# A change to a kernel

A Trainium2 kernel in Tile. Each change is traced through the code before it is run; then its result is given, and at the end why.

## The inputs

From the reference program:

~~~python
D_MODEL = 2048
BATCH = 1
SEQ = 512
DEPTH = 1
D_MIX = D_MODEL
GLA_HEADS = 4
GLA_DK = 64
GLA_DV = 128
GLA_GATE_RANK = 16
GLA_GATE_NORMALIZER = 16.0
HGRN_HEADS = 4
HGRN_DK = 128
HGRN_DV = 128
MLA_HEADS = 8
MLA_Q_RANK = 512
MLA_KV_RANK = 512
MLA_NOPE = 128
MLA_ROPE = 64
MLA_DV = 128
ROPE_THETA = 10000.0
D_FF = -(-8 * D_MODEL // (3 * 256)) * 256
CHUNK = 64
Q_BLOCK = 128
EPS = 1e-6
IN_SIZES = (
    GLA_HEADS * GLA_DK,
    GLA_HEADS * GLA_DK,
    GLA_HEADS * GLA_DV,
    GLA_GATE_RANK,
    GLA_HEADS * GLA_DV,
    HGRN_HEADS * HGRN_DK,
    HGRN_HEADS * HGRN_DK,
    HGRN_HEADS * HGRN_DV,
    HGRN_HEADS * HGRN_DV,
    MLA_Q_RANK,
    MLA_KV_RANK,
    MLA_ROPE,
)
D_IN = sum(IN_SIZES)
kernel_name = "hybrid_gla_hgrn2_mla_sandwich_trunk"
_first_inputs = setup_inputs
_narrow_inputs = setup_inputs
~~~

The reference program's inputs, by name, type and shape:

~~~text
x: float32 [1, 512, 2048]
positions: int32 [1, 512]
attn_pre_norm: float32 [1, 2048]
w_in: float32 [1, 2048, 4688]
gla_gate_w2: float32 [1, 16, 256]
gla_gate_b: float32 [1, 256]
gla_out_norm: float32 [1, 128]
hgrn_lb_logits: float32 [1, 512]
hgrn_out_norm: float32 [1, 128]
mla_q_norm: float32 [1, 512]
mla_wq_b: float32 [1, 512, 1536]
mla_kv_norm: float32 [1, 512]
mla_wkv_b: float32 [1, 512, 2048]
mla_out_norm: float32 [1, 1024]
w_out: float32 [1, 2048, 2048]
attn_post_norm: float32 [1, 2048]
ffn_pre_norm: float32 [1, 2048]
w_gate: float32 [1, 2048, 5632]
w_up: float32 [1, 2048, 5632]
w_down: float32 [1, 5632, 2048]
ffn_post_norm: float32 [1, 2048]
~~~

## The kernel

This version passes the check below. Parts that the changes do not touch are left out, as marked.

~~~python
from contextlib import ExitStack
import numpy as np
import concourse.bass as bass
import concourse.tile as tile
from concourse import mybir
F32 = mybir.dt.float32
F32R = mybir.dt.float32r
I32 = mybir.dt.int32
U8 = mybir.dt.uint8
AF = mybir.ActivationFunctionType
ALU = mybir.AluOpType
PSUM = bass.MemoryType.PSUM
P = 128
S = 512
D = 2048
KT = D // P
DFF = 5632
FT = DFF // P
EPS = 1e-6
NTT = S // P
NU = 62
NMIX = 15
NEXT = 22
NR = 3
NHU = 30
NEA = 8
NPRE = 24
NUNIT = FT
NLAST = 6
LOGEXP = "natural_log_exp_and_others"
NPOOL = 16
NWARM = 8
LEVELS = (64, 32, 16, 8, 4, 2, 1)
O_GQ, O_GK, O_GV, O_GLOW, O_GOUT = 0, 256, 512, 1024, 1040
O_HQ, O_HF, O_HI, O_HOUT = 1552, 2064, 2576, 3088
O_QC, O_KVC, O_KPE = 3600, 4112, 4624
C_PRE, C_POST, C_FFN = 0, 16, 32
C_MQ, C_MKV, C_MO = 48, 52, 56
C_GO, C_HO, C_LB, C_GB = 64, 65, 66, 70
C_INVF, C_SGN = 72, 73
NCC = 74
TWO_PI = 2.0 * np.pi
M23 = float(1.5 * 2 ** 23)
M34 = float(1.5 * 2 ** 34)
def _bits12(v):
    m, e = np.frexp(v)
    return float(np.ldexp(np.floor(m * 4096.0), e - 12))
# ... lines 48 to 50 left out
class Net:
    def __init__(self, tc, t, out):
        self.tc = tc
        self.nc = tc.nc
        self.t = t
        self.out = out
        self.uid = 0
    def nm(self, s):
        self.uid += 1
        return f"{s}{self.uid}"
    def u(self, dt=F32):
        return self.U.tile([P, 512], dt, tag="u", name=self.nm("u"))
    def mx(self, dt=F32):
        return self.M.tile([P, 512], dt, tag="m", name=self.nm("m"))
    def sm(self, n=4, dt=F32):
        return self.C.tile([P, 8], dt, tag="small", name=self.nm("sm"), bufs=20)[:, :n]
    def acc(self):
        return self.PA.tile([P, 512], F32, tag="acc", name=self.nm("acc"))
    def aux(self):
        return self.PX.tile([P, 512], F32, tag="aux", name=self.nm("aux"))
    def hp(self, off=40000):
        return self.tc.high_priority(off)
    def wload(self, src, n=1024):
        st = self.R.tile([P, 1024], F32, tag="ws", name=self.nm("ws"), bufs=NR)[:, :n]
        self.nc.sync.dma_start(st, src)
        return st
    def whi(self, st, n=1024):
        h = self.R.tile([P, 1024], F32R, tag="wh", name=self.nm("wh"), bufs=NR)[:, :n]
        self.nc.scalar.activation(h, st, AF.Copy)
        return h
    def wlo(self, st, h, n=1024, pool=0):
        nc = self.nc
        lo = self.R.tile([P, 1024], F32R, tag="wl", name=self.nm("wl"), bufs=NR)[:, :n]
        d = n - pool
        nc.vector.tensor_tensor(lo[:, :d], st[:, :d], h[:, :d], op=ALU.subtract)
        if pool:
            nc.gpsimd.tensor_tensor(lo[:, d:], st[:, d:], h[:, d:], op=ALU.subtract)
        return lo
    def wsplit(self, src, n=1024):
        with self.hp():
            st = self.wload(src, n)
            h = self.whi(st, n)
            return h, self.wlo(st, h, n)
    def mm3(self, ps, ah, al, bh, bl, start, stop):
        mm = self.nc.tensor.matmul
        mm(ps, lhsT=ah, rhs=bh, start=start, stop=False)
        mm(ps, lhsT=ah, rhs=bl, start=False, stop=False)
        mm(ps, lhsT=al, rhs=bh, start=False, stop=stop)
    def split(self, src, hi=None, lo=None, alloc=None):
        alloc = alloc or self.u
        hi = alloc(F32R) if hi is None else hi
        lo = alloc(F32R) if lo is None else lo
        self.nc.scalar.activation(hi, src, AF.Copy)
        self.nc.vector.tensor_tensor(lo, src, hi, op=ALU.subtract)
        return hi, lo
    def gemm_fm(self, w, blk, xs, evac, ps=None):
        nk = len(xs)
        ps = ps or [self.acc(), self.acc()]
# ... lines 109 to 116 left out
        with self.hp():
            for c in range(2):
                evac(c, ps[c])
    def gemm_tm(self, w, blk, xs, evac):
        nk = len(xs)
        ps = [self.acc() for _ in range(NTT)]
# ... lines 123 to 132 left out
        with self.hp():
            for tt in range(NTT):
                evac(tt, ps[tt])
    def rstd(self, ss, n, cols, eng=None):
        nc = self.nc
        eng = eng or nc.vector
        v = self.sm(cols)
        nc.vector.tensor_scalar(v, ss, 1.0 / n, EPS, op0=ALU.mult, op1=ALU.add)
        ii = self.sm(cols, I32)
        nc.vector.tensor_scalar(ii, v.bitcast(I32), 1, None, op0=ALU.logical_shift_right)
        y = self.sm(cols)
        nc.vector.tensor_scalar(y.bitcast(I32), ii, -1.0, 1597463007.0,
                                op0=ALU.mult, op1=ALU.add)
        w = self.sm(cols)
        eng.tensor_scalar(v, v, -0.5, None, op0=ALU.mult)
        for _ in range(3):
            eng.tensor_tensor(w, y, y, op=ALU.mult)
            eng.tensor_tensor(w, w, v, op=ALU.mult)
            if eng is nc.vector:
                eng.scalar_tensor_tensor(y, w, 1.5, y, op0=ALU.add, op1=ALU.mult)
            else:
                eng.tensor_scalar(w, w, 1.5, None, op0=ALU.add)
                eng.tensor_tensor(y, y, w, op=ALU.mult)
        return y
    def colsum(self, sqs, ps=None):
        ps = self.aux()[:, :NTT] if ps is None else ps
        for tt in range(NTT):
            for i, sq in enumerate(sqs):
                self.nc.tensor.matmul(ps[:, tt:tt + 1], lhsT=sq[:, tt * P:(tt + 1) * P],
                                      rhs=self.one, start=i == 0, stop=i == len(sqs) - 1)
        return ps
    def bcast(self, r):
        ps = self.aux()
        for tt in range(NTT):
            self.nc.tensor.matmul(ps[:, tt * P:(tt + 1) * P],
                                  lhsT=r[:, tt:tt + 1].broadcast_to([P, P]),
                                  rhs=self.ident, start=True, stop=True)
        return ps
    def colrms(self, sqs, n):
        return self.rstd(self.colsum(sqs), n, NTT)
    def run(self, ctx):
        tc, nc, t = self.tc, self.nc, self.t
        E = ctx.enter_context
        self.C = E(tc.tile_pool(name="cst", bufs=1))
        self.R = E(tc.tile_pool(name="ring", bufs=1))
        self.U = E(tc.tile_pool(name="uni", bufs=NU))
        self.PA = E(tc.tile_pool(name="pacc", bufs=4, space=PSUM))
        self.PX = E(tc.tile_pool(name="paux", bufs=4, space=PSUM))
        nc.scalar.preload_act_table_set(LOGEXP)
        self.consts()
        with tc.tile_pool(name="mix", bufs=NMIX) as self.M:
            c = lambda shape, dt, name: self.M.tile(shape, dt, name=name, bufs=1)
            self.rmask = c([P, 512], F32, "rmask")
            self.causal = c([P, 640], F32, "causal")
            self.w2 = c([P, 256], F32, "w2")
            self.rbx = c([P, 512], F32, "rbx")
            self.kph = c([P, 512], F32R, "kph")
            self.kpl = c([P, 512], F32R, "kpl")
            self.mixer()
        with tc.tile_pool(name="ec", bufs=1, reuse_waits="tile") as self.EC:
            self.wout()
        with tc.tile_pool(name="ext", bufs=NEXT, reuse_waits="tile") as self.M:
            self.down()
    def consts(self):
        nc, t = self.nc, self.t
        c = lambda shape, dt, name: self.C.tile(shape, dt, name=name)
        self.col = c([P, NCC], F32, "col")
        with self.hp():
            nc.sync.dma_start(self.col, t["cols"])
        self.ident = c([P, P], F32, "ident")
        self.one = c([P, 1], F32, "one")
        nc.gpsimd.memset(self.one, 1.0)
        self.lmask = c([P, 7 * 64], U8, "lmask")
    def g(self, i):
        return self.col[:, i:i + 1]
    def load_xk(self, k):
        nc, t = self.nc, self.t
        with self.hp():
            st = self.mx()
            nc.sync.dma_start(st, t["xT"][k])
            xh, xl = self.u(F32R), self.u(F32R)
            nc.scalar.activation(xh, st, AF.Copy, scale=self.g(C_PRE + k))
            nc.vector.scalar_tensor_tensor(xl, st, self.g(C_PRE + k), xh,
                                           op0=ALU.mult, op1=ALU.subtract)
            self.x.append((xh, xl))
        if k == 0:
            self.xss = st
            nc.scalar.activation(st, st, AF.Square)
        else:
            nc.scalar.activation(st, st, AF.Square)
            (nc.vector if k % 2 else nc.gpsimd).tensor_tensor(self.xss, self.xss, st, op=ALU.add)
    def wfirst(self, src):
        nc = self.nc
        r = [self.R.tile([P, 1024], dt, tag=tag, name=self.nm(tag), bufs=NR)
             for dt, tag in ((F32, "ws"), (F32R, "wh"), (F32R, "wl"))]
        for k in range(4):
            st, h, lo = (v[:, k * 256:(k + 1) * 256] for v in r)
            if k == 0:
                self.load_xk(0)
            with self.hp():
                nc.sync.dma_start(st, src[:, k * 256:(k + 1) * 256])
                nc.scalar.activation(h, st, AF.Copy)
                nc.vector.tensor_tensor(lo, st, h, op=ALU.subtract)
            if k:
                self.load_xk(k)
        return r[1], r[2]
    def first_blocks(self, w, evac):
# ... lines 240 to 246 left out
        ps = [[self.acc(), self.acc()] for _ in range(2)]
# ... lines 248 to 263 left out
        self.rx = self.C.tile([P, NTT], F32, name="rx")
# ... lines 265 to 278 left out
        wf, wt = t["wf"], t["wt"]
        def scaled(dst, fn=None, mul=None):
            def ev(c, ps):
                o = self.u()
                dst.append(o)
                if mul is None:
                    nc.vector.tensor_tensor(o, ps, self.rbx, op=ALU.mult)
                else:
                    nc.vector.scalar_tensor_tensor(o, ps, mul, self.rbx,
                                                   op0=ALU.mult, op1=ALU.mult)
                if fn is not None:
                    nc.scalar.activation(o, o, fn)
            return ev
        def tokmaj(dst, fn=AF.Copy):
            def ev(tt, ps):
                o = self.u()
                dst.append(o)
                nc.scalar.activation(o, ps, fn, scale=self.rx[:, tt:tt + 1])
            return ev
        hf, hq, hi, gk, gq, gv, qc, kvc = ([] for _ in range(8))
# ... lines 299 to 305 left out
        done = []
        def hgrn(h):
            k, b = self.hgrn_prep(h, hf[h])
            yield
            yield from self.gla_group(hq[h], k, b, 1.0, [(hi, h, 0, P, 4 + h)], done)
        def gla(p):
            b = self.gla_prep(p, kpe)
            yield
            yield from self.gla_group(gq[p], gk[p], b, 1.0 / 16.0,
                                      [(gv, 2 * p, 0, 64, 2 * p),
                                       (gv, 2 * p + 1, 64, 128, 2 * p + 1)], done)
        def weave(*gens):
            gens = list(gens)
            while gens:
                for g in list(gens):
                    if next(g, 0) == 0:
                        gens.remove(g)
# ... lines 323 to 350 left out
        def finish():
            for idx, o, r in done:
                sg = gates[2 + idx // 4]
                hs = slice(idx % 4 * P, (idx % 4 + 1) * P)
                for c in range(NTT):
                    cs = slice(c * P, (c + 1) * P)
                    nc.vector.scalar_tensor_tensor(o[:, cs], o[:, cs], r[:, c:c + 1],
                                                   sg[c][:, hs], op0=ALU.mult, op1=ALU.mult)
                y[idx] = o
# ... lines 360 to 366 left out
    def prep_lb(self):
        nc = self.nc
        lg = self.col[:, C_LB:C_LB + 4]
        c = lambda n: self.C.tile([P, 4], F32, name=n)
# ... lines 371 to 381 left out
        nc.vector.tensor_scalar(self.lbn, self.lba, -1.0, None, op0=ALU.mult)
    def softlog(self, src, bias=0.0):
        nc = self.nc
        l = self.mx()
        nc.scalar.activation(l, src, AF.Abs, bias=bias)
        nc.scalar.activation(l, l, AF.Exp, scale=-1.0)
        nc.scalar.activation(l, l, AF.Ln, bias=1.0)
        return l
    def scan(self, lg):
        b = self.mx()
        self.nc.vector.tensor_tensor_scan(b, self.rmask, lg, 0.0, op0=ALU.mult, op1=ALU.add)
        return b
    def hgrn_prep(self, h, x):
        nc = self.nc
        l = self.softlog(x)
        nc.vector.scalar_tensor_tensor(x, x, 0.0, l, op0=ALU.min, op1=ALU.subtract)
        nc.vector.tensor_scalar(x, x, self.lbc[:, h:h + 1], None, op0=ALU.add)
        l2 = self.softlog(x, self.lbn[:, h:h + 1])
        nc.vector.scalar_tensor_tensor(l, x, self.lba[:, h:h + 1], l2, op0=ALU.max, op1=ALU.add)
        b = self.scan(l)
        nc.scalar.activation(x, l, AF.Exp)
        nc.vector.tensor_scalar(x, x, -1.0, 1.0, op0=ALU.mult, op1=ALU.add)
        return x, b
    def low80(self):
        nc, t = self.nc, self.t
        ps = self.acc()
# ... lines 408 to 417 left out
    def gla_prep(self, p, low):
        nc = self.nc
        ps = self.aux()
        nc.tensor.matmul(ps, lhsT=self.w2[64:80, p * P:(p + 1) * P], rhs=low[64:80, :],
                         start=True, stop=True)
        z = self.mx()
        nc.scalar.activation(z, ps, AF.Identity, bias=self.g(C_GB + p))
        l = self.softlog(z)
        nc.vector.scalar_tensor_tensor(z, z, 0.0, l, op0=ALU.min, op1=ALU.subtract)
        return self.scan(z)
    def gla_group(self, q, k, b, esc, heads, done):
        nc = self.nc
        mm = nc.tensor.matmul
        nh = len(heads)
        A = []
# ... lines 433 to 445 left out
        for li, s in enumerate(LEVELS):
# ... lines 447 to 481 left out
            else:
                qt = self.M.tile([P, 256], F32, tag="qt", name=self.nm("qt"), bufs=4)
# ... lines 484 to 511 left out
        ps = self.aux()
# ... lines 513 to 516 left out
        ps = self.aux()
# ... lines 518 to 521 left out
        st = self.mx()
# ... lines 523 to 529 left out
        ss = self.sm(NTT * nh)
        for hi, (v, vh, p0, p1, idx) in enumerate(heads):
# ... lines 532 to 548 left out
        for hi, (idx, o) in enumerate(res):
            done.append((idx, o, rs[:, hi * NTT:(hi + 1) * NTT]))
    def rope_tables(self):
# ... lines 552 to 554 left out
        V = nc.vector
# ... lines 556 to 572 left out
    def rope(self, x, p1, y):
        nc = self.nc
        xs = self.mx()
        for b in range(0, p1, 64):
            nc.scalar.copy(xs[b:b + 32], x[b + 32:b + 64])
            nc.scalar.copy(xs[b + 32:b + 64], x[b:b + 32])
        nc.gpsimd.tensor_tensor(xs[:p1], xs[:p1], self.sinT[:p1], op=ALU.mult)
        nc.vector.tensor_tensor(y[:p1], x[:p1], self.cosT[:p1], op=ALU.mult)
        nc.vector.tensor_tensor(y[:p1], y[:p1], xs[:p1], op=ALU.add)
    def rope_k(self, low):
        nc = self.nc
        y = self.mx()
        self.rope(low, 64, y)
        nc.scalar.copy(y[64:128], y[0:64])
        self.split(y, self.kph, self.kpl)
# ... lines 588 to 597 left out
        ps = self.bcast(self.colrms(sqs[:1], 512))
        for i, x in enumerate(xs):
            nc.vector.scalar_tensor_tensor(x, x, self.g(c0 + i), ps, op0=ALU.mult, op1=ALU.mult)
    def mla(self, qn, kvn, y):
        nc, t = self.nc, self.t
        mm = nc.tensor.matmul
        scale = (128 + 64) ** -0.5
        ssum = self.u()
        hd = {}
# ... lines 607 to 610 left out
                def ev_v(tt, ps):
                    o = self.u()
                    nc.scalar.copy(o, ps)
                    v.append(o)
# ... lines 615 to 675 left out
        def transp(s, nk):
            pt = self.aux()
            for c in range(0, nk, P):
                nc.tensor.transpose(pt[:, c:c + P], s[:, c:c + P], self.ident)
            pT = self.mx()
            nc.scalar.copy(pT[:, :nk], pt[:, :nk])
            return pT
# ... lines 683 to 712 left out
        NUN = 8 * NTT
# ... lines 714 to 732 left out
        self.ssum = ssum
    def wout_chunk(self, y, b, kc, ps, ts=slice(0, S)):
        wh, wl = self.wsplit(self.t["wo"][b, kc])
        for k4 in range(4):
            k = kc * 4 + k4
            yh, yl = y[k]
            for c in range(2):
                sl = slice(k4 * 256 + c * P, k4 * 256 + (c + 1) * P)
                self.mm3(ps[c][:, ts], wh[:, sl], wl[:, sl], yh[:, ts], yl[:, ts],
                         k % 8 == 0, k % 8 == 7)
# ... lines 743 to 760 left out
    def wout(self):
        tc, nc = self.tc, self.nc
        p2 = self.wps2
        self.ms = []
        with ExitStack() as ea:
            self.M = ea.enter_context(tc.tile_pool(name="ea", bufs=NEA, reuse_waits="tile"))
            with self.hp():
                for b in range(2):
                    for c in range(2):
                        m, q = self.u(), self.mx()
                        nc.scalar.copy(m, self.wps[b][c])
                        nc.vector.tensor_copy(q, p2[b][c])
                        self.ms.append(m)
                        p2[b][c] = q
            with tc.manual_schedule(engines={mybir.EngineType.PE, mybir.EngineType.DVE,
                                             mybir.EngineType.Activation, mybir.EngineType.Pool}):
                self.bridge(p2, ea)
    def ev(self):
        return self.EC.tile([P, 256], F32, tag="ev", name=self.nm("ev"), bufs=5)
    def gv(self):
        return self.EC.tile([P, 512], F32, tag="g", name=self.nm("g"), bufs=4)
    def bridge(self, q01, ea):
        tc, nc, t, y = self.tc, self.nc, self.t, self.y
        H = (slice(0, 256), slice(256, 512))
        tt_ = nc.vector.tensor_tensor
        x2d, hd, pcd = t["x2d"], t["hd"], t["pcd"]
        ss = self.C.tile([P, 16], F32, name="ss2")
        mss = self.mx()
        ps, rs, sqs = {}, {}, {}
        pre_, post, cur = {}, {}, [0]
        hq = lambda: self.M.tile([P, 256], F32, tag="hq", name=self.nm("hq"), bufs=12)
        rm = [self.EC.tile([P, 256], F32, name=f"rm{i}") for i in range(2)]
        r2 = [self.EC.tile([P, 256], F32, name=f"r2{i}") for i in range(2)]
        def at(d, i, f, *args):
            d.setdefault(i, []).append((f, args))
        def ocolsum():
            rs["o"] = self.colsum([self.ssum])
        def orstd():
            rs["o"] = self.rstd(rs["o"], 1024, NTT)
        def obcast():
            rs["o"] = self.bcast(rs["o"])
        def ocopy():
            self.rbm = self.u()
            nc.scalar.copy(self.rbm, rs["o"])
        def ofix(k):
            m, q = self.ms[k], q01[k // 2][k % 2]
            nc.gpsimd.tensor_tensor(q, q, self.rbm, op=ALU.mult)
            nc.gpsimd.tensor_tensor(m, m, q, op=ALU.add)
            sq = mss if k == 0 else q
            nc.scalar.activation(sq, m, AF.Square)
            if k:
                nc.gpsimd.tensor_tensor(mss, mss, sq, op=ALU.add)
        def wout_mm(b, kc, hf):
            def f(wh, wl):
                if kc % 2 == 0:
                    al = self.aux if kc else self.acc
                    ps[b, hf, kc // 2] = al()[:, :256], al()[:, :256]
                p = ps[b, hf, kc // 2]
                for k4 in range(4):
                    k = kc * 4 + k4
                    yh, yl = y[k]
                    for c in range(2):
                        sl = slice(k4 * 256 + c * P, k4 * 256 + (c + 1) * P)
                        self.mm3(p[c], wh[:, sl], wl[:, sl], yh[:, H[hf]], yl[:, H[hf]],
                                 k % 8 == 0, k % 8 == 7)
            return f
        def evac(b, hf):
            if hf == 0:
                self.ms += [self.u(), self.u()]
            m = [self.ms[2 * b + c][:, H[hf]] for c in range(2)]
            for c in range(2):
                tt_(m[c], ps[b, hf, 1][c], self.rbm[:, H[hf]], op=ALU.mult)
            for c in range(2):
                tt_(m[c], m[c], ps[b, hf, 0][c], op=ALU.add)
            sqs[b, hf] = []
            for c in range(2):
                sq = hq()
                nc.scalar.activation(sq, self.ms[2 * b + c][:, H[hf]], AF.Square)
                if b < 7:
                    nc.gpsimd.tensor_tensor(mss[:, H[hf]], mss[:, H[hf]], sq, op=ALU.add)
                sqs[b, hf].append(sq)
        def colsum(hf):
            p = self.aux()
            for i in range(2):
                tt = 2 * hf + i
                ws = [mss[:, tt * P:(tt + 1) * P]]
                ws += [q[:, i * P:(i + 1) * P] for q in sqs[7, hf]]
                for j, wq in enumerate(ws):
                    nc.tensor.matmul(p[:, i:i + 1], lhsT=wq, rhs=self.one,
                                     start=j == 0, stop=j == len(ws) - 1)
            rs[hf] = p[:, :2]
        def rstd(hf):
            rs[hf] = self.rstd(rs[hf], D, 2)
        def bcast(hf):
            p = self.aux()
            for i in range(2):
                nc.tensor.matmul(p[:, i * P:(i + 1) * P],
                                 lhsT=rs[hf][:, i:i + 1].broadcast_to([P, P]),
                                 rhs=self.ident, start=True, stop=True)
            rs[hf] = p[:, :256]
        def rcopy(dst, hf):
            nc.scalar.copy(dst[hf], rs[hf])
        xr = {}
        def xload(hf, k):
            xr[k] = hq()
            nc.sync.dma_start(xr[k], t["xT"][k][:, H[hf]])
        def xk(hf, k):
            m, x = self.ms[k][:, H[hf]], xr.pop(k)
            nc.vector.scalar_tensor_tensor(m, m, self.g(C_POST + k), rm[hf],
                                           op0=ALU.mult, op1=ALU.mult)
            nc.gpsimd.tensor_tensor(m, x, m, op=ALU.add)
        trp = {}
        def tr(kq, tt):
            p = trp[kq, tt] = self.aux()
            for k4 in range(4):
                nc.tensor.transpose(p[:, k4 * P:(k4 + 1) * P],
                                    self.ms[kq * 4 + k4][:, tt * P:(tt + 1) * P], self.ident)
        def trout(kq, tt):
            p = trp.pop((kq, tt))
            o, q = self.mx(), self.mx()
            nc.scalar.copy(o, p)
            nc.sync.dma_start(x2d[tt, kq], o)
            nc.scalar.activation(q, o, AF.Square, accum_out=ss[:, 4 * tt + kq:4 * tt + kq + 1])
        def rstd2(hf):
            r = self.sm(2)
            nc.vector.reduce_sum(r, ss[:, 8 * hf:8 * hf + 8].rearrange("p (t k) -> p t k", t=2),
                                 axis=mybir.AxisListType.X)
            rs[hf] = self.rstd(r, D, 2)
        A = {n: [None] * 8 for n in ("A11", "A12", "A22", "S1", "S2", "S3", "S4")}
        def asplit(n, k, x):
            a = A[n][k] = self.u(F32R)
            nc.scalar.activation(a[:, :256], x, AF.Copy)
            at(pre_, cur[0] + 1, tt_, a[:, 256:], x, a[:, :256], ALU.subtract)
        def uk(hf, k):
            m = self.ms[k][:, H[hf]]
            nc.vector.scalar_tensor_tensor(m, m, self.g(C_FFN + k), r2[hf],
                                           op0=ALU.mult, op1=ALU.mult)
            if hf == 0:
                asplit(("A11", "A12")[k // 8], k % 8, m)
# ... lines 900 to 920 left out
        def tmp():
            return self.EB.tile([P, 1024], F32, tag="wt", name=self.nm("wt"), bufs=4)
        def tdiff(u, o, a, b):
            d = un[u]
            d[o] = tmp()
            tt_(d[o], d[a], d[b], op=ALU.subtract)
        def early(u, n):
            if n < 3:
                un[u][SRC[n]] = self.wload(wgu[u, n - 1])
            elif n == 6:
                tdiff(u, "t2", "22", "t1")
            elif n == 7:
                tdiff(u, "t3", "22", "12")
            elif n == 3:
                tdiff(u, "t4", "t2", "21")
        def raws(u):
# ... lines 937 to 939 left out
            for q in (2, 3):
                st = self.EB.tile([P, 1024], F32, tag="wsx", name=self.nm("wsx"), bufs=3)
# ... lines 942 to 948 left out
        SRC = {1: "11", 2: "21", 6: "t2", 7: "t3", 5: "t1", 3: "22", 4: "t4"}
        KIND = {1: "A11", 2: "A12", 3: "S4", 4: "A22", 5: "S1", 6: "S2", 7: "S3"}
        def prod(u, n, pre):
            def f(wh, wl):
                cnt[0] += 1
                p = (self.acc if pre or cnt[0] % 2 else self.aux)()[:, :256]
                for k in range(8):
                    a, c = A[KIND[n]][k], slice(k * P, (k + 1) * P)
                    self.mm3(p, wh[:, c], wl[:, c], a[:, :256], a[:, 256:], k == 0, k == 7)
                un[u][n] = p
            return f
# ... lines 960 to 989 left out
        def hout(u):
            d = un[u]
            tt_(d["v"], d["v"], d["g"], op=ALU.mult)
            nc.sync.dma_start(hd[u], d["v"])
            un[u] = None
        items = [(lambda b=b, kc=kc: self.wload(t["wo"][b, kc]), wout_mm(b, kc, hf), 256)
                 for hf in range(2) for b in range(2, 8) for kc in range(4)]
        NB = 24
# ... lines 998 to 1001 left out
        for k in range(4):
            at(pre_, 5 + 2 * k, ofix, k)
        for hf in range(2):
            o = hf * NB
            for b in range(2, 8):
                at(pre_, o + 4 * (b - 2) + 5, evac, b, hf)
            z = o + NB
            at(post, z + 1, colsum, hf)
            at(pre_, z + 3, rstd, hf)
            at(post, z + 4, bcast, hf)
            at(pre_, z + 6, rcopy, rm, hf)
            for k in range(KT):
                at(pre_, z + 4 + k // 2, xload, hf, k)
                at(pre_, z + 6 + k // 2, xk, hf, k)
            for kq in range(4):
                for tt in range(2):
                    at(post, z + 9 + 2 * kq, tr, kq, 2 * hf + tt)
                    at(pre_, z + 10 + 2 * kq, trout, kq, 2 * hf + tt)
            at(pre_, z + 17, rstd2, hf)
            at(post, z + 17 + hf, bcast, hf)
            at(pre_, z + 19 + hf, rcopy, r2, hf)
            if hf == 0:
                for k in range(KT):
                    at(pre_, z + 19 + k // 2, uk, hf, k)
            else:
                for k in range(8):
                    at(pre_, z + 20 + 3 * k, uk, hf, k)
                    at(pre_, z + 20 + 3 * k, uk, hf, k + 8)
                    at(pre_, z + 21 + 3 * k, spair, k, 0)
                    at(pre_, z + 22 + 3 * k, spair, k, 1)
        for u0 in range(0, NPRE, 4):
            for n in (1, 2):
                for u in range(u0, min(u0 + 4, NPRE)):
                    i = len(items)
                    items.append((lambda u=u, n=n: self.wload(wgu[u, n - 1]), prod(u, n, True), 256))
                    at(pre_, i + 1, pevac, u, n, True)
        npre = len(items)
        tops = {}
        for u in (*range(NPRE, NUNIT), *range(NPRE)):
            for n in ((6, 7, 5, 3, 4) if u < NPRE else (1, 2, 6, 7, 5, 3, 4)):
                i = len(items)
                if n == 6:
                    at(tops, i - 2, raws, u)
                    at(tops, i - 1, tdiff, u, "t1", "12", "11")
                at(tops, i, early, u, n)
                items.append((lambda u=u, n=n: un[u][SRC[n]], prod(u, n, False), 0))
                at(pre_, i + 1, pevac, u, n, False)
            at(pre_, i + 2, hout, u)
        srcs, his, los = [], [], []
        nt = 0
        for i in range(len(items) + 2):
            cur[0] = i
            n = min(i + 3, len(items))
            while len(srcs) < n:
                srcs.append(items[len(srcs)][0]())
            while len(his) < n:
                his.append(self.whi(srcs[len(his)]))
            for f, args in sorted(pre_.get(i, ()), key=lambda v: v[0] is not rcopy):
                f(*args)
            if i + 5 == npre:
                nt = npre - 2
                ea.close()
                self.EB = ea.enter_context(tc.tile_pool(name="eb", bufs=1, reuse_waits="tile"))
            while nt and nt <= i + 3:
                for f, args in tops.get(nt, ()):
                    f(*args)
                nt += 1
            while len(los) < n:
                j = len(los)
                los.append(self.wlo(srcs[j], his[j], 1024, items[j][2] if j > NPOOL else 0))
            if i < len(items):
                items[i][1](his[i], los[i])
                his[i] = los[i] = srcs[i] = None
            for f, args in post.get(i, ()):
                f(*args)
    def down(self):
        nc, t = self.nc, self.t
        hs = []
        def load(k):
            h = self.u() if k < NHU else self.mx()
            nc.sync.dma_start(h, t["hd"][k])
            hs.append(h)
        for k in range(4):
            load(k)
        gr, x2 = [], {}
        def loads():
            for i in range(4):
                gr.append(self.u())
                nc.scalar.dma_start(gr[i], t["grow"][:, i * 512:(i + 1) * 512].broadcast_to([P, 512]))
            for tt in range(NTT):
                for c in range(4):
                    x2[tt, c] = self.u()
                    nc.scalar.dma_start(x2[tt, c], t["x2d"][tt, c])
        fg, ssc = {}, {}
        def evac(p, tt, ps):
            if p == 0:
                ssc[tt] = self.C.tile([P, 4], F32, name=f"ssc{tt}")
            for c in range(2):
                cc = p * 2 + c
                f = self.u()
                nc.scalar.activation(f, ps[c], AF.Square, accum_out=ssc[tt][:, cc:cc + 1])
                nc.vector.tensor_tensor(f, ps[c], gr[cc], op=ALU.mult)
                fg[tt, cc] = f
        for p in range(2):
            ps = {tt: (self.acc(), self.aux()) for tt in range(NTT)}
            nlast = NLAST if p else 0
            for k in range(FT - nlast):
                wh, wl = self.wsplit(t["wd"][p, k])
                if p == 0 and k + 4 < FT:
                    load(k + 4)
                with self.hp():
                    hh, hl = self.split(hs[k], alloc=self.mx if p or k > 16 else self.u)
                if p == 0 and k == 24:
                    loads()
                for tt in range(NTT):
                    ts = slice(tt * P, (tt + 1) * P)
                    for c in range(2):
                        cs = slice(c * 512, (c + 1) * 512)
                        self.mm3(ps[tt][c], hh[:, ts], hl[:, ts], wh[:, cs], wl[:, cs],
                                 k == 0, k == FT - 1)
            if not p:
                for tt in range(NTT):
                    evac(p, tt, ps[tt])
                continue
            last = []
            for k in range(FT - nlast, FT):
                with self.hp():
                    st = self.wload(t["wd"][p, k])
                    last.append((self.split(hs[k], alloc=self.mx), [self.split(st[:, :512]),
                                                     self.split(st[:, 512:])]))
            for tt in range(NTT):
                ts = slice(tt * P, (tt + 1) * P)
                for i, ((hh, hl), w) in enumerate(last):
                    for c in range(2):
                        self.mm3(ps[tt][c], hh[:, ts], hl[:, ts], *w[c], False, i == nlast - 1)
                evac(p, tt, ps[tt])
                ss = self.sm(1)
                nc.vector.reduce_sum(ss, ssc[tt], axis=mybir.AxisListType.X)
                r = self.rstd(ss, D, 1)
                for cc in range(4):
                    nc.vector.scalar_tensor_tensor(fg[tt, cc], fg[tt, cc], r, x2[tt, cc],
                                                   op0=ALU.mult, op1=ALU.add)
                    nc.sync.dma_start(self.out[tt * P:(tt + 1) * P, cc * 512:(cc + 1) * 512],
                                      fg[tt, cc])
def _fm(w, cols=None):
    if cols is not None:
        w = w[:, cols]
    k, n = w.shape
    return np.ascontiguousarray(
        w.reshape(k // 512, 4, P, n // 256, 256).transpose(3, 0, 2, 1, 4)
    ).reshape(n // 256, k // 512, P, 1024)
def _tm(w, cols):
    w = w[:, cols]
    k, n = w.shape
    return np.ascontiguousarray(
        w.reshape(k // 256, 2, P, n // 512, 512).transpose(3, 0, 2, 1, 4)
    ).reshape(n // 512, k // 256, P, 1024)
def _r(a, n):
    return np.arange(a, a + n)
def _layout(i):
    f = {k: np.asarray(v) for k, v in i.items()}
    a = {}
    a["xT"] = np.ascontiguousarray(
        f["x"][0].T).reshape(KT, P, S)
    w = f["w_in"][0]
    a["wf"] = _fm(w, np.concatenate([
        _r(O_HF, 512), _r(O_HQ, 512), _r(O_GK, 256), _r(O_GQ, 256),
        _r(O_QC, 512), _r(O_KVC, 512)]))
    a["wt"] = _tm(w, np.concatenate([_r(O_HI, 512), _r(O_GV, 512), _r(O_GOUT, 512),
                                     _r(O_HOUT, 512)]))
    a["w80"] = np.ascontiguousarray(
        w[:, np.concatenate([_r(O_KPE, 64), _r(O_GLOW, 16)])]
        .reshape(2, 8, P, 80).transpose(0, 2, 1, 3)).reshape(2, P, 640)
    q = f["mla_wq_b"][0]
    kv = f["mla_wkv_b"][0]
    a["wqr"] = np.ascontiguousarray(
        q[:, np.concatenate([_r(192 * h + 128, 64) for h in range(8)])]
        .reshape(4, P, 4, P).transpose(2, 1, 0, 3)).reshape(4, P, 512)
    a["wqk"] = _fm(np.concatenate(
        [m[:, c] for h in range(8) for m, c in ((q, _r(192 * h, 128)), (kv, _r(256 * h, 128)))],
        axis=1))
    a["wkvv"] = _tm(kv, np.concatenate([_r(256 * h + 128, 128) for h in range(8)]))
    a["wo"] = _fm(f["w_out"][0])
    a["wgu"] = np.ascontiguousarray(np.stack([f["w_gate"][0], f["w_up"][0]])
                                    .reshape(2, 2, 8, P, FT, P).transpose(4, 0, 1, 3, 2, 5)
                                    ).reshape(FT, 4, P, 1024)
    a["wd"] = np.ascontiguousarray(
        f["w_down"][0].reshape(FT, P, 2, 1024).transpose(2, 0, 1, 3))
    a["w2"] = np.ascontiguousarray(f["gla_gate_w2"][0])
    a["pos"] = np.ascontiguousarray(f["positions"].reshape(1, S))
    a["grow"] = np.ascontiguousarray(f["ffn_post_norm"].reshape(1, D))
    T = lambda n: f[n][0].reshape(-1, P).T
    invf = np.float32(10000.0) ** (-np.arange(0, 64, 2, dtype=np.float32) / np.float32(64.0))
    sgn = np.where(np.arange(P) % 64 < 32, -1.0, 1.0).astype(np.float32)
    a["cols"] = np.ascontiguousarray(np.concatenate([
        T("attn_pre_norm"), T("attn_post_norm"), T("ffn_pre_norm"), T("mla_q_norm"),
        T("mla_kv_norm"), T("mla_out_norm"), T("gla_out_norm"), T("hgrn_out_norm"),
        T("hgrn_lb_logits"), T("gla_gate_b"), np.tile(invf, 4)[:, None], sgn[:, None]], axis=1))
# ... lines 1200 to 1202 left out
    a["lmask"] = np.concatenate(
        [((j // (2 * s) == ii // s) & (j % (2 * s) < s)).astype(np.int32) for s in LEVELS], axis=1)
    a["rmask"] = np.ascontiguousarray(np.broadcast_to(
        (np.arange(S) % P != 0).astype(np.float32), (P, S)))
    a["causal"] = np.where(np.arange(640)[None, :] - 384 <= j, 0.0, -1e30).astype(np.float32)
    return a
def kernel(**inputs):
    import concourse.bacc as bacc
    from concourse.bass_utils import run_bass_kernel_spmd
    arrays = _layout(inputs)
    nc = bacc.Bacc("TRN2", target_bir_lowering=False, num_devices=1)
    t = {n: nc.dram_tensor(n + "_in", v.shape, mybir.dt.from_np(v.dtype),
                           kind="ExternalInput").ap() for n, v in arrays.items()}
    for n, shape in (("x2d", (4, 4, P, 512)), ("hd", (FT, P, 512)), ("pcd", (NPRE, 2, P, 256))):
        t[n] = nc.dram_tensor(n, shape, F32, kind="Internal").ap()
    out = nc.dram_tensor("out_y", (S, D), F32, kind="ExternalOutput").ap()
    with tile.TileContext(nc, schedule_with_timeline_sim=True) as tc, ExitStack() as ctx:
        Net(tc, t, out).run(ctx)
    r = run_bass_kernel_spmd(nc, [{n + "_in": v for n, v in arrays.items()}], core_ids=[0])
    return r.results[0]["out_y"].reshape(1, S, D)
~~~

## The check

Each version is built for the chip and then run in the instruction-level simulator with its race detector on. The run must end, and the outputs must be finite and agree with the reference within bounds. A version can fail by a data race, a semaphore race, a deadlock, NaN or inf, wrong values, a read of memory that it has not written, or a refusal by the build. The simulator fills memory that was never written with NaN and refuses most reads of bytes that still belong to an earlier tile. Tile gives a tile its slot at its first write; tiles of one tag take their slots in the order in which the code first writes them, while other ready work may be reordered; a deadlock over slots is found when the kernel is built.

## Change 1, to the kernel above

~~~diff
--- before.py
+++ after.py
@@ -20,13 +20,10 @@
 NTT = S // P
 NU = 62
 NMIX = 15
-NEXT = 22
 NR = 3
-NHU = 30
 NEA = 8
 NPRE = 24
 NUNIT = FT
-NLAST = 6
 LOGEXP = "natural_log_exp_and_others"
 NPOOL = 16
 NWARM = 8
@@ -191,8 +188,6 @@
             self.mixer()
         with tc.tile_pool(name="ec", bufs=1, reuse_waits="tile") as self.EC:
             self.wout()
-        with tc.tile_pool(name="ext", bufs=NEXT, reuse_waits="tile") as self.M:
-            self.down()
     def consts(self):
         nc, t = self.nc, self.t
         c = lambda shape, dt, name: self.C.tile(shape, dt, name=name)
@@ -1047,6 +1042,7 @@
                 items.append((lambda u=u, n=n: un[u][SRC[n]], prod(u, n, False), 0))
                 at(pre_, i + 1, pevac, u, n, False)
             at(pre_, i + 2, hout, u)
+        self.down_items(items, pre_, post, tops, at)
         srcs, his, los = [], [], []
         nt = 0
         for i in range(len(items) + 2):
@@ -1074,75 +1070,194 @@
                 his[i] = los[i] = srcs[i] = None
             for f, args in post.get(i, ()):
                 f(*args)
-    def down(self):
+    def down_items(self, items, pre_, post, tops, at):
         nc, t = self.nc, self.t
-        hs = []
-        def load(k):
-            h = self.u() if k < NHU else self.mx()
-            nc.sync.dma_start(h, t["hd"][k])
-            hs.append(h)
-        for k in range(4):
-            load(k)
-        gr, x2 = [], {}
-        def loads():
+        base = len(items)
+        duos = [NPRE + 4 * d for d in range((FT - NPRE) // 4)] + [4 * d for d in range(NPRE // 4)]
+        chunks = [duos[i:i + 2] for i in range(0, len(duos), 2)]
+        nchunk = len(chunks)
+        S, raw, W = {}, {}, {}
+        acc = {}
+        bank = {}
+        gr, x2, ssc = {}, {}, {}
+        D, G = nc.vector, nc.gpsimd
+        def sload(d):
+            r = raw[d] = {}
+            for n, e, hs in (("11", 0, 0), ("21", 0, 256), ("22", 1, 256), ("12", 1, 0)):
+                r[n] = self.u()
+                nc.sync.dma_start(
+                    r[n].rearrange("p (k s) -> p k s", k=2),
+                    t["hd"][d + e:d + 4:2].rearrange("k p s -> p k s")[:, :, hs:hs + 256])
+        def ssum13(d):
+            r = raw[d]
+            r["S1"] = self.u()
+            G.tensor_tensor(r["S1"], r["21"], r["22"], op=ALU.add)
+            G.tensor_tensor(r["21"], r["11"], r["21"], op=ALU.subtract)
+            r["S3"] = r.pop("21")
+        def ssum2(d):
+            r = raw[d]
+            G.tensor_tensor(r["11"], r["S1"], r["11"], op=ALU.subtract)
+            r["S2"] = r.pop("11")
+        def ssum4(d):
+            r = raw[d]
+            G.tensor_tensor(r["S2"], r["12"], r["S2"], op=ALU.subtract)
+            r["S4"] = r.pop("S2")
+        KEY = {"A11": "11", "A12": "12", "A22": "22", "S1": "S1", "S2": "S2", "S3": "S3",
+               "S4": "S4"}
+        def conv(d, kind):
+            src = raw[d][KEY[kind]]
+            S[d, kind] = self.split(src)
+        ORDER = (1, 5, 6, 3, 7, 4, 2)
+        KIND = {1: "A11", 2: "A12", 3: "S4", 4: "A22", 5: "S1", 6: "S2", 7: "S3"}
+        SRC = {1: "11", 2: "21", 3: "22", 4: "t4", 5: "t1", 6: "t2", 7: "t3"}
+        ROW = {"11": (0, 0), "12": (0, 1), "21": (1, 0), "22": (1, 1)}
+        TAG = {"11": "wt", "21": "wt", "12": "wsx", "22": "ws"}
+        def wtile(tag):
+            if tag == "ws":
+                return self.R.tile([P, 1024], F32, tag="ws", name=self.nm("ws"), bufs=NR)
+            return self.EB.tile([P, 1024], F32, tag=tag, name=self.nm(tag),
+                                bufs={"wt": 4, "wsx": 3}[tag])
+        def load(c, p, d, q):
+            st = W[c, p, d, q] = wtile(TAG[q])
+            nc.sync.dma_start(st, t["wd"][p, duos.index(d), ROW[q][0] * 2 + ROW[q][1]])
+        def tsum(c, p, d, n):
+            w = lambda q: W[c, p, d, q]
+            if n == 5:
+                o = w("11") if len(chunks[c]) > 1 else wtile("wt")
+                D.tensor_tensor(o, w("12"), w("11"), op=ALU.subtract)
+                W[c, p, d, "t1"] = o
+            elif n == 6:
+                o = w("11")
+                D.tensor_tensor(o, w("22"), w("t1"), op=ALU.subtract)
+                W[c, p, d, "t2"] = o
+            elif n == 7:
+                G.tensor_tensor(w("12"), w("22"), w("12"), op=ALU.subtract)
+                W[c, p, d, "t3"] = w("12")
+            else:
+                D.tensor_tensor(w("t2"), w("21"), w("t2"), op=ALU.subtract)
+                W[c, p, d, "t4"] = w("t2")
+        def prod(c, p, n, d):
+            def f(wh, wl):
+                if (c, p, n) == (0, 0, 1):
+                    bank["X"] = [self.acc(), self.acc()]
+                    bank["Z"] = [self.acc(), self.acc()]
+                if c == 0 and n == 2 and d == chunks[0][0]:
+                    bank[p] = [self.aux(), self.aux()]
+                ps = bank["X" if n in (1, 6, 7) else p if n == 2 else "Z"]
+                hi, lo = S[d, KIND[n]]
+                first = d == chunks[c][0] and (n in (1, 5, 4) or (n == 2 and c == 0))
+                last = d == chunks[c][-1]
+                for tt in range(2):
+                    for j in range(2):
+                        a = slice(j * 256 + tt * P, j * 256 + (tt + 1) * P)
+                        w = slice(j * 512, (j + 1) * 512)
+                        mm = lambda l, r, st, sp: nc.tensor.matmul(
+                            ps[tt], lhsT=l[:, a], rhs=r[:, w], start=st, stop=sp,
+                            skip_group_check=True)
+                        mm(hi, wh, first and j == 0, False)
+                        mm(hi, wl, False, False)
+                        mm(lo, wh, False, last and j == 1)
+            return f
+        EV = {1: ("C11",), 5: ("C22",), 6: ("C12",), 3: ("C12",), 7: ("C22", "C21"), 4: ("C21",)}
+        def evac(c, p, n):
+            ps = bank["X" if n in (1, 6, 7) else "Z"]
+            for name in EV[n]:
+                for tt in range(2):
+                    a = acc.get((p, name, tt))
+                    if a is None:
+                        a = acc[p, name, tt] = self.u()
+                        nc.scalar.copy(a, ps[tt])
+                    elif p and n != 7:
+                        g = self.gv()
+                        nc.scalar.copy(g, ps[tt])
+                        G.tensor_tensor(a, a, g, op=ALU.add)
+                    else:
+                        D.tensor_tensor(a, ps[tt], a, op=ALU.add)
+        def tail_loads():
             for i in range(4):
-                gr.append(self.u())
-                nc.scalar.dma_start(gr[i], t["grow"][:, i * 512:(i + 1) * 512].broadcast_to([P, 512]))
-            for tt in range(NTT):
-                for c in range(4):
-                    x2[tt, c] = self.u()
-                    nc.scalar.dma_start(x2[tt, c], t["x2d"][tt, c])
-        fg, ssc = {}, {}
-        def evac(p, tt, ps):
-            if p == 0:
-                ssc[tt] = self.C.tile([P, 4], F32, name=f"ssc{tt}")
-            for c in range(2):
-                cc = p * 2 + c
-                f = self.u()
-                nc.scalar.activation(f, ps[c], AF.Square, accum_out=ssc[tt][:, cc:cc + 1])
-                nc.vector.tensor_tensor(f, ps[c], gr[cc], op=ALU.mult)
-                fg[tt, cc] = f
-        for p in range(2):
-            ps = {tt: (self.acc(), self.aux()) for tt in range(NTT)}
-            nlast = NLAST if p else 0
-            for k in range(FT - nlast):
-                wh, wl = self.wsplit(t["wd"][p, k])
-                if p == 0 and k + 4 < FT:
-                    load(k + 4)
-                with self.hp():
-                    hh, hl = self.split(hs[k], alloc=self.mx if p or k > 16 else self.u)
-                if p == 0 and k == 24:
-                    loads()
-                for tt in range(NTT):
-                    ts = slice(tt * P, (tt + 1) * P)
-                    for c in range(2):
-                        cs = slice(c * 512, (c + 1) * 512)
-                        self.mm3(ps[tt][c], hh[:, ts], hl[:, ts], wh[:, cs], wl[:, cs],
-                                 k == 0, k == FT - 1)
-            if not p:
-                for tt in range(NTT):
-                    evac(p, tt, ps[tt])
-                continue
-            last = []
-            for k in range(FT - nlast, FT):
-                with self.hp():
-                    st = self.wload(t["wd"][p, k])
-                    last.append((self.split(hs[k], alloc=self.mx), [self.split(st[:, :512]),
-                                                     self.split(st[:, 512:])]))
-            for tt in range(NTT):
-                ts = slice(tt * P, (tt + 1) * P)
-                for i, ((hh, hl), w) in enumerate(last):
-                    for c in range(2):
-                        self.mm3(ps[tt][c], hh[:, ts], hl[:, ts], *w[c], False, i == nlast - 1)
-                evac(p, tt, ps[tt])
-                ss = self.sm(1)
-                nc.vector.reduce_sum(ss, ssc[tt], axis=mybir.AxisListType.X)
-                r = self.rstd(ss, D, 1)
+                gr[i] = self.u()
+                nc.sync.dma_start(gr[i], t["grow"][:, i * 512:(i + 1) * 512].broadcast_to([P, 512]))
+            for tt in (2, 3, 0, 1):
                 for cc in range(4):
-                    nc.vector.scalar_tensor_tensor(fg[tt, cc], fg[tt, cc], r, x2[tt, cc],
-                                                   op0=ALU.mult, op1=ALU.add)
-                    nc.sync.dma_start(self.out[tt * P:(tt + 1) * P, cc * 512:(cc + 1) * 512],
-                                      fg[tt, cc])
+                    x2[tt, cc] = self.u()
+                    nc.sync.dma_start(x2[tt, cc], t["x2d"][tt, cc])
+        def stat(p, name, tt, eng=None):
+            f = acc[p, name, tt]
+            row, col = int(name[1]) - 1, int(name[2]) - 1
+            tok, cc = 2 * row + tt, 2 * col + p
+            if tok not in ssc:
+                ssc[tok] = self.C.tile([P, 4], F32, name=f"ssc{tok}")
+            if name == "C11":
+                D.tensor_tensor(f, bank[p][tt], f, op=ALU.add)
+            sq = self.gv()
+            nc.scalar.activation(sq, f, AF.Square, accum_out=ssc[tok][:, cc:cc + 1])
+            (eng or G).tensor_tensor(f, f, gr[cc], op=ALU.mult)
+        def final(tok):
+            ss = self.sm(1)
+            D.reduce_sum(ss, ssc[tok], axis=mybir.AxisListType.X)
+            r = self.rstd(ss, D_, 1)
+            row, tt = tok // 2, tok % 2
+            for cc in range(4):
+                f = acc[cc % 2, f"C{row + 1}{cc // 2 + 1}", tt]
+                D.scalar_tensor_tensor(f, f, r, x2[tok, cc], op0=ALU.mult, op1=ALU.add)
+                nc.sync.dma_start(self.out[tok * P:(tok + 1) * P, cc * 512:(cc + 1) * 512], f)
+        D_ = 2048
+        for d in chunks[0]:
+            at(pre_, base - 16, sload, d)
+        steps = {"A11": -10, "S1": -7, "S2": -4, "S4": 0, "S3": 2, "A22": 5, "A12": 8}
+        for k, d in enumerate(chunks[0]):
+            at(pre_, base - 13 + k, ssum13, d)
+            at(pre_, base - 8 + k, ssum2, d)
+            at(pre_, base - 2 + k, ssum4, d)
+            for kind, o in steps.items():
+                at(pre_, base + o + k, conv, d, kind)
+        for c, ds in enumerate(chunks):
+            nd = len(ds)
+            for p in range(2):
+                b0 = len(items)
+                lead = {"11": -6, "12": -5, "22": -4, "21": 1}
+                if b0 == base:
+                    lead = {"11": -4, "12": -3, "22": -2, "21": 1}
+                for q, o in lead.items():
+                    for k, d in enumerate(ds):
+                        at(pre_, b0 + o + k, load, c, p, d, q)
+                for o, n in enumerate(ORDER):
+                    for k, d in enumerate(ds):
+                        i = len(items)
+                        if n in (5, 6, 4):
+                            at(tops, i, tsum, c, p, d, n)
+                        elif n == 7:
+                            at(tops, i - 2, tsum, c, p, d, n)
+                        items.append((lambda c=c, p=p, d=d, n=n: W[c, p, d, SRC[n]],
+                                      prod(c, p, n, d), 0))
+                    if n in EV:
+                        at(pre_, len(items), evac, c, p, n)
+                if c + 1 < nchunk:
+                    nx = chunks[c + 1]
+                    for k, d in enumerate(nx):
+                        if p == 0:
+                            at(pre_, b0 + 2 + k, sload, d)
+                            at(pre_, b0 + 8 + 2 * k, ssum13, d)
+                        else:
+                            at(pre_, b0 + 2 + k, ssum2, d)
+                            at(pre_, b0 + 6 + k, ssum4, d)
+                            for o, n in enumerate(ORDER):
+                                at(pre_, b0 + 2 * o + k, conv, d, KIND[n])
+        end = len(items)
+        at(pre_, end - 15, tail_loads)
+        done = {0: ("C12", "C22", "C21", "C11")}
+        for k, name in enumerate(done[0]):
+            for tt in range(2):
+                at(pre_, end - 6 + k, stat, 0, name, tt)
+        for name, o in (("C12", -2), ("C22", -1), ("C21", 0)):
+            for tt in range(2):
+                at(pre_, end + o, stat, 1, name, tt)
+        for tok in (2, 3):
+            at(pre_, end, final, tok)
+        for tt in range(2):
+            at(pre_, end + 1, stat, 1, "C11", tt, D)
+        for tok in (0, 1):
+            at(pre_, end + 1, final, tok)
 def _fm(w, cols=None):
     if cols is not None:
         w = w[:, cols]
@@ -1185,8 +1300,10 @@
     a["wgu"] = np.ascontiguousarray(np.stack([f["w_gate"][0], f["w_up"][0]])
                                     .reshape(2, 2, 8, P, FT, P).transpose(4, 0, 1, 3, 2, 5)
                                     ).reshape(FT, 4, P, 1024)
+    order = [NPRE + 4 * d for d in range((FT - NPRE) // 4)] + [4 * d for d in range(NPRE // 4)]
     a["wd"] = np.ascontiguousarray(
-        f["w_down"][0].reshape(FT, P, 2, 1024).transpose(2, 0, 1, 3))
+        f["w_down"][0].reshape(FT // 4, 2, 2, P, 2, 2, 512)[[k // 4 for k in order]]
+        .transpose(5, 0, 2, 4, 3, 1, 6)).reshape(2, FT // 4, 4, P, 1024)
     a["w2"] = np.ascontiguousarray(f["gla_gate_w2"][0])
     a["pos"] = np.ascontiguousarray(f["positions"].reshape(1, S))
     a["grow"] = np.ascontiguousarray(f["ffn_post_norm"].reshape(1, D))
~~~

### Trace

1. The diff, hunk by hunk.
- Constants: `NEXT`, `NHU`, `NLAST` removed.
- `run`: pool "ext" and `down()` removed.
- `bridge`: `down_items` appends to `items`, `pre_`, `tops` before the step loop, inside the manual schedule.
- `down_items`: Strassen-Winograd down projection. It uses tags "u" (62 slots), "wt" (4), "wsx" (3), "ws"/"wh"/"wl" (3 each), "g" (4), PSUM "acc" (banks X, Z) and "aux" (`bank[0]`, `bank[1]`), DRAM `hd`, `x2d`, `wd`, `out`.
- `_layout`: `wd` becomes (2, 11, 4, P, 1024).

2. Sizes. FT=44, NPRE=24. `duos` = [24,28,32,36,40,0,4,8,12,16,20]. `chunks` = [24,28],[32,36],[40,0],[4,8],[12,16],[20]. Each (c,p) adds 14 items, 7 for the last chunk. The loop runs to `len(items)+1` = end+1, so the entries at `end + 1` execute. The name `D` is rebound to `nc.vector`, and `final` uses `D_` = 2048.

3. `hd` reads. Units run 24..43, then 0..23 with 5 items each, so at base-16 `hout` has been traced for units 24..31. `hd[d+e:d+4:2]` gives rows d,d+2 or d+1,d+3. In `wd`, the axis transposed to the quadrant row is the low bit of k, and the j axis is the high bit, which matches e and `k=2`. The operands are F32 DMAs into SBUF on `nc.sync`, which is legal.

4. Does a weight source exist when the loop fetches it? At step i, `srcs.append(items[len(srcs)][0]())` covers items up to i+2 and runs before `pre_`. `tops[nt]` runs at step nt-3.
- First group: item base needs W"11" at step base-2, loaded at base-4. Item base+1 is fetched at base-1, loaded at base-3.
- `tsum` n=5 for item base+2 runs at step base-1 and needs "12", loaded at base-3. For k=1 it runs at base, with the load at base-2.
- n=6 for item base+4 runs at base+1, with "22" loaded at base-2.
- n=4 for item b0+10 runs at b0+7, with "21" loaded at b0+1.
No KeyError arises.

5. In-place weights, k=0. `whi` of item j is traced at step j-2, and `wlo` in the same step after `tops`.
- Item b0 (src "11"): whi and wlo at b0-2. `tsum` n=5 overwrites "11" at b0-1, after both.
- Item b0+2 (t1): split at b0. n=6 overwrites it at b0+1.
- Item b0+4 (t2): split at b0+2. t4 is written at b0+7.
- n=7, keyed i-2 = b0+6, runs at b0+3, after t1 read "12".
For nd=1, item b0 is split at b0-2, in the step of `tsum` n=5 and before `wlo`, which is why `wtile("wt")` is used. n=6 writes "11" at b0-1. t4 (item b0+5) is written at b0+2, after t2 is split at b0. The order holds.

6. Algebra, with T1=B12-B11, T2=B22-T1, T3=B22-B12, t4=B21-T2. X holds P1, P1+P6, P1+P6+P7. Z holds P5, P5+P3, then is reset for P4' = A22·t4.
- C11 = P1 + `bank[p]` (P2).
- C12 = (P1+P6)+(P5+P3).
- C22 = P5+(P1+P6+P7).
- C21 = (P1+P6+P7)+P4'.
These are the Winograd sums. `ssum4` overwrites S2 at base-2+k, after `conv` S2 at base-4+k. For later chunks `ssum2` at b0+2+k follows A11 at b0+k, S2 is converted at b0+4+k, and `ssum4` precedes `conv` S4 in list order at b0+6+k. Each `conv` of the next chunk stores under a new d. Each `evac` sits in `pre_` of the step whose item next writes that bank, so it is traced first.

7. Slots of tag "ws" in steady state, which needs care because three slots feed `wload` too. In the first group "22" tiles are written at base-2 and base-1. Their last read is `wlo` of items base+6 and base+7, at base+4 and base+5. The next group loads "22" at b0'-4 = base+10. `early` with n<3 is over by then, and `raws` has lines left out. Two of three slots are enough.

8. Tag "wt", 4 slots. In steady state "11" k=0,1 is loaded at b0-6, b0-5 and lives until t4 is split at b0+8, b0+9. "21" is loaded at b0+1, b0+2 and lives until b0+10, b0+11. The next "11" is loaded at b0+8 in `pre_`, with all four held. Its slot frees after `whi` and `wlo` of item b0+10. That `wlo` is traced later in step b0+8, but on the DVE, while the DMA is on the sync queue, which is not in the manual engine set. That `wlo` needs a "wl" slot freed by the PE on item b0+7, which has no dependence on this DMA. No cycle forms here. At the start, `tdiff` for unit 23 holds t1, t2, t3, t4 over items base-5..base-1; the loads at base-4 and base-3 only delay until t2 and t3 are split.

9. Tag "u", 62 slots, at base-16. `spair` is left out. The printed `A` has 7×8 = 56 tiles, each `self.u(F32R)` through `asplit`. `prod` reads `A[KIND[n]][k]` for every unit, and unit 23 uses kinds S2, S3, S1, S4, A22 at items base-5..base-1. A11 and A12 are last read by unit 43, about 120 items earlier. So 40 tiles stay live until base-5, leaving 22 free.

10. New "u" demand up to base-5. `sload`: 8 at base-16. `ssum13`: +2 at base-13, base-12, total 10. `conv` A11: +4 at base-10, base-9, total 14. `conv` S1: +4 at base-7, base-6, total 18. Raw S1 frees after `ssum2` and its `conv`. That is at most 18 of 22. From base-5 each item releases 8 tiles, so the start fits.

11. Peak in steady state. `acc` holds 2×4×2 = 16 tiles. S for the current chunk is 2×7×2 = 28. Raw for the next chunk is 10, loaded in p=0. The total is 54. In p=1, `conv` of kind o for duo k is traced at b0+2o+k, in `pre_`, before the item that frees the old pair: +2, briefly 56 to 58. For c=0 `acc` is still filling. It fits under 62.

12. Tail. end-15 lies one step before the last chunk, since b0(5,0) = end-14, so it is step b0+13 of (4,1). Live at that point: `acc` 16, S for duo 20 is 14 (A12 converted at b0+12), and old S is 2 until item end-15 runs. That gives 30 to 32. `tail_loads` adds 4+16 = 20, giving 52. It fits.

13. PSUM. X and Z take all four "acc" slots at item base, and `bank[0]`, `bank[1]` all four "aux" slots until the end. The gate/up products finish at base-1 and `pevac` follows at base, before the item. `rstd` in `final` uses no PSUM. Every group has its own bank, and `first` is set on j==0 only. With `skip_group_check`, matmuls continue after `stop`; the Trainium skill, PSUM — Partial Sum Buffer, states that the last flag has no effect and that a synchronised mid-group read is allowed. GpSimd operands are all SBUF, and each DVE add has one PSUM input.

14. Tail order. The p=0 statistics run at end-6..end-3, after the p=0 evacs, the last at end-8. For p=1, b0 = end-7: C12 is complete at b0+4 = end-3, C22 at end-2, C21 at end-1, each before its `stat`. Tokens 2,3 have all four `ssc` columns before `final` at end. Tokens 0,1 get C11 at end+1 first. SBUF does not grow with "ext" gone.

15. Weighing. No fault is certain. The riskiest point is the load `W[c, p, d, q] = wtile(TAG[q])` into a full "wt" ring, closed by `wlo` of item b0+10 being independent of that DMA. Next is rounding from the Winograd sums, held small by the three `mm` terms. The forecast is a pass, with a slot deadlock as the main residual risk.

Verdict before the run: it passes the check (chance of passing: 62 in 100).

### Result

The version read memory that it had not written, or went out of bounds.

~~~text
RuntimeError: Attempt to read data for psum tensor acc3176_18709 (id: 615) accessed memory that's potentially conflicting with
  - acc3144_18534 (line 65, 
~~~

## Trying a fix

The cut message says a read through `acc3176_18709` met bytes conflicting with the earlier `acc3144_18534`; "line 65" belongs to the latter. In `down_items`, `if (c, p, n) == (0, 0, 1):` is true twice, because chunk 0 holds duos 24 and 28. Item base starts X for duo 24. Item base+1 replaces all four tiles by new ones, yet its `first` is False, since d is 28: its matmuls accumulate on a slot last written by a gate/up product. The name distance of 32 makes `acc3176` likely one of these second X tiles. Duo 24's P1 is lost as well. A repair must allocate once; starting again for duo 28 would still drop that product. The `bank[p]` line already tests the duo.

~~~diff
--- before.py
+++ after.py
@@ -1139,5 +1139,5 @@
         def prod(c, p, n, d):
             def f(wh, wl):
-                if (c, p, n) == (0, 0, 1):
+                if (c, p, n, d) == (0, 0, 1, chunks[0][0]):
                     bank["X"] = [self.acc(), self.acc()]
                     bank["Z"] = [self.acc(), self.acc()]
~~~

X and Z are now made only at item base, where `first` is True, so duo 28 adds to duo 24's product and `evac` reads tiles that were started. Z is first written by item base+2, also with a start. The four tiles fill the four "acc" slots once and stay. No new space is asked for. The remaining risk is a fault hidden behind this one: slots of "u" or "wt", or rounding in the Winograd sums. A pass is likelier than not. Chance of passing: 77 in 100.

The patched version passed the check.

The run confirms that the patched condition in `down_items` was the fault of the failing version, and the check finds none behind it; the patched version was not run on a chip. The patch cures it: all of duo 24's products stay in the sum, no order is added, and nothing of the change is given up. Testing whether `bank` already has "X" would mend it too.

## Why change 1 failed

The rule comes from the Trainium skill, PSUM — Partial Sum Buffer: a matmul without the first flag adds wherever an earlier matmul left the written-bit set. Before the change, `down` made its accumulators once per `p` and started each at `k == 0`.

A chip would be harmed (not run): unless the new tiles landed on the dropped tiles' banks, duo 24's P1 is lost and stale sums are added where bits are set, with no error raised.

The trace in hindsight. Step 13 went wrong: "X and Z take all four "acc" slots at item base". It assumed that the allocation runs once, without running `prod` for item base+1, although step 4 had itself listed both items. It also misplaced Z, which is first written at item base+2 (n=5) and takes its slots there.

The same step noted that "`first` is set on j==0 only" but never paired `first` with the tile that each matmul writes. Comparing the "acc" line with the next test, `if c == 0 and n == 2 and d == chunks[0][0]:`, would have shown the missing guard.

Step 6, "X holds P1", is false for group (0,0), where X misses one duo's product. Step 6 also says that each `evac` sits in the step "whose item next writes that bank", which is false: the item of that step writes another bank, as n=5 writes Z after the `evac` of n=1 has read X. Its conclusion, that the `evac` is traced before the next write, still holds.

Step 8 says that the first loads of "wt" wait only until t2 and t3 of unit 23 are split. That is false for t2: `tdiff(u, "t4", "t2", "21")` still reads it at step base-5, two steps after its split. The loads at base-4 and base-3 are traced later, so this does no harm.

Step 15, "No fault is certain", falls with them. The "wt" slot risk named there is no fault: the patched version has the same lines and passes.

To carry over. Where a PSUM tile is allocated under a condition inside a per-item closure, evaluate that condition for every item, and check that the first matmul into each new tile has `start=True`, or that VectorE has zeroed the tile and no matmul into it has the flag.
